# A change to a kernel

A Trainium2 kernel in raw Bass. Each change is traced through the code before it is run; then its result is given, and at the end why.

## The inputs

From the reference program:

~~~python
D_MODEL = 1024
BATCH = 1
SEQ = 1024
DEPTH = 1
DEC_BATCH = 8
DEC_SEQ = 16
PAST_LEN = 256
CHUNK = 64
HEAD_DIM = 64
D_MIX = D_MODEL
D_FOX = D_MIX // 4
H_FOX = D_FOX // HEAD_DIM
D_BAND = D_MIX // 4
H_BAND = D_BAND // HEAD_DIM
D_LRU = D_MIX // 2
LRU_BLOCKS = 8
LRU_BW = D_LRU // LRU_BLOCKS
LRU_CONV = 4
RGLRU_C = 8.0
BAND_PREV = 8
BAND_LEN = (BAND_PREV + 1) * CHUNK
BAND_KEEP = BAND_PREV * CHUNK
REL_CLIP = 128
N_REL = REL_CLIP + CHUNK
D_FF = 3 * D_MODEL
FFN_CONV = 3
FOX_QBLOCK = 128
RMS_EPS = 1e-6
NEG_INF = -1e30
ATTN_SCALE = HEAD_DIM ** -0.5
SPLIT_SIZES = (D_FOX, D_FOX, D_FOX, H_FOX, D_LRU, D_LRU, D_BAND, D_BAND, D_BAND)
N_IN = 3 * D_FOX + H_FOX + 2 * D_LRU + 3 * D_BAND
kernel_name = 'hybrid_streaming_encoder_step'
~~~

The reference program's inputs, by name, type and shape:

~~~text
x_prompt: float32 [1, 1024, 1024]
x_sample: float32 [8, 16, 1024]
cache_fox_k: float32 [1, 8, 256, 4, 64]
cache_fox_v: float32 [1, 8, 256, 4, 64]
cache_fox_logf: float32 [1, 8, 256, 4]
cache_band_k: float32 [1, 8, 256, 4, 64]
cache_band_v: float32 [1, 8, 256, 4, 64]
state_lru_h: float32 [1, 8, 512]
state_lru_conv: float32 [1, 8, 3, 512]
state_ffn_conv: float32 [1, 8, 2, 3072]
norm_g: float32 [1, 4, 1024]
w_in: float32 [1, 1024, 2564]
b_forget: float32 [1, 4]
lru_conv_w: float32 [1, 4, 512]
lru_conv_b: float32 [1, 512]
lru_wa: float32 [1, 8, 64, 64]
lru_ba: float32 [1, 512]
lru_wx: float32 [1, 8, 64, 64]
lru_bx: float32 [1, 512]
lru_lambda: float32 [1, 512]
rel_bias: float32 [1, 4, 192]
w_out: float32 [1, 1024, 1024]
w_up: float32 [1, 1024, 6144]
ffn_conv_w: float32 [1, 3, 3072]
ffn_conv_b: float32 [1, 3072]
w_down: float32 [1, 3072, 1024]
~~~

## The kernel

This version passes the check below. Parts that the changes do not touch are left out, as marked.

~~~python
from contextlib import ExitStack
import concourse.bass as bass
from concourse import mybir
F32 = mybir.dt.float32
F32R = mybir.dt.float32r
BF16 = mybir.dt.bfloat16
ALU = mybir.AluOpType
ACT = mybir.ActivationFunctionType
AX = mybir.AxisListType
P = 128
D = 1024
KD = D // P
SEQ = 1024
NPT = SEQ // P
NS, TS = 8, 16
T = SEQ + NS * TS
NT = T // P
CW = T // 3
PAST = 256
CHUNK, HD = 64, 64
H = 4
DH = H * HD
DL = 512
LT = DL // P
LCONV, FCONV = 4, 3
DFF = 3072
FT = DFF // P
FG = 2
NG = FT // FG
NREL = 192
BANDW = 640
EPS = 1e-6
QS = -(HD ** -0.5)
BIG = 1e30
START = 3e38
SK = PAST + TS
LH = LCONV - 1
LPAD = LH + SEQ + NS * (LH + TS)
LW = LPAD - LH
FH = FCONV - 1
FPAD = FH + SEQ + NS * (FH + TS)
FW = FPAD - FH
C_FQ, C_FK, C_FV, C_FA = 0, DH, 2 * DH, 3 * DH
C_X = 3 * DH + H
C_Y = C_X + DL
C_BQ = C_Y + DL
C_BK, C_BV = C_BQ + DH, C_BQ + 2 * DH
UNITS = [("x", C_X), ("x", C_X + 256), ("y", C_Y), ("y", C_Y + 256), ("fk", C_FK), ("fv", C_FV),
         ("bk", C_BK), ("bv", C_BV), ("fq", C_FQ), ("bq", C_BQ)]
KV = ("fk", "fv", "bk", "bv")
NU = len(UNITS)
MIX_OF_X = [0, 1, 6, 7]
def projection_outputs():
    outs = []
    for u, (kind, _) in enumerate(UNITS):
        first = {"x": 2 * u, "y": 2 * (u - 2)}.get(kind, 0)
        outs += [(kind, u, first + c) for c in range(3 if kind in KV else 2)]
    for j, after in enumerate(GATES_AFTER):
        at = outs.index(after) + 1
        outs[at:at] = [("gate_r", None, j), ("gate_i", None, j)]
    at = outs.index(("bv", 7, 2)) + 1
    outs[at:at] = [("fa", None, 0)]
    return outs
GATES_AFTER = [("y", 2, 1), ("fk", 4, 0), ("fv", 5, 1), ("bk", 6, 1)]
OUTS = projection_outputs()
NO = len(OUTS)
KV_OUTS = [n for n, out in enumerate(OUTS) if out[0] in KV]
def last_output(u):
    return max(n for n, o in enumerate(OUTS) if o[1] == u)
def attention_steps():
    fox = [("pf", h, i) for i in range(NPT) for h in range(H)]
    band = [("pb", h, i) for i in range(NPT) for h in range(H)]
    pairs = range(NS // 2)
    def with_keys(steps):
        n = len(steps) - 2 * len(pairs)
        mixed = [x for p in pairs for x in (("kt", p), steps[n + 2 * p], steps[n + 2 * p + 1])]
        return steps[:n] + mixed
    turns = {k: [(k, c) for c in range(3)] for k in ("kf", "kb")}
    return (turns["kf"] + fox[:20] + turns["kb"] + with_keys(fox[20:]) + [("sf", p) for p in pairs] + with_keys(band[:16]) + [("sb", p) for p in pairs]
            + band[16:])
STEPS = attention_steps()
NSTEP = len(STEPS)
REAL = [n for n, st in enumerate(STEPS) if st[0][0] != "k"]
COUNT = {n: r for r, n in enumerate(REAL)}
NREAL = len(REAL)
KEY_TURNS = [n for n, st in enumerate(STEPS) if st[0] == "kt"]
FIRST = {kind: min(n for n in REAL if STEPS[n][0] == kind) for kind in ("pf", "sf", "pb", "sb")}
LAST = {kind: max(n for n in REAL if STEPS[n][0] == kind) for kind in ("pf", "sf", "pb", "sb")}
REL_FILL_AT, SAMPLE_TABLES_AT, BAND_TABLES_AT = 9, 13, FIRST["sf"] - 12
OUT_SPLITS = [LAST["sb"] + 4 + 2 * q for q in range(6)]
def key_blocks(step):
    if step[0] == "pf":
        return 0, step[2] + 1
    first = max(0, step[2] - 4)
    return first, step[2] - first + 1
# ... lines 96 to 113 left out
STORES = stage_stores()
def stores_until(slot, s):
    return sum(len(STORES[q]) for q in range(s + 1) if q % 2 == slot)
def bank_of(q):
    return (6 + q) % 8
class Chain:
    def __init__(self, eng, sem):
        self.eng, self.sem, self.base, self.n = eng, sem, 0, 0
    def __call__(self, ins):
        self.n += 1
        ins.then_inc(self.sem, 1)
        self.eng.wait_ge(self.sem, self.base + self.n)
def encoder_step(nc, i, o):
    with ExitStack() as ctx:
        def sb(name, shape, dt=F32, stack=ctx):
            return stack.enter_context(nc.sbuf_tensor(name, shape, dt))
        def sem(name):
            return ctx.enter_context(nc.semaphore(name))
# ... lines 132 to 137 left out
        stat = sb("stat", [P, 320])
        logf = sb("logf", [P, NT, H])
        with ExitStack() as s:
            act_hi = sb("act_hi", [P, KD, T], F32R, s)
            act_lo = sb("act_lo", [P, KD, T], F32R, s)
# ... lines 143 to 158 left out
            w_hi = sb("w_hi", [P, 3, 2048], F32R, s)
            w_lo = sb("w_lo", [P, 3, 2048], F32R, s)
# ... lines 161 to 166 left out
        raw = sb("raw", [P, 2, 1024])
# ... lines 168 to 173 left out
            f_acc = sb("f_acc", [P, NT, D], F32, s)
# ... lines 175 to 202 left out
            x1 = sb("x1", [P, D], F32, s)
            y2 = sb("y2", [P, D], F32, s)
# ... lines 205 to 209 left out
        PS = ctx.enter_context(nc.psum_tensor("PS", [P, 8, 512], F32))
        x1_dram = nc.dram_tensor("x1_scratch", [T, D], F32, kind="Internal").ap()
        cum_dram = nc.dram_tensor("cum_scratch", [H, SEQ], F32, kind="Internal").ap()
        rel_dram = nc.dram_tensor("rel_scratch", [P, H * 384], F32, kind="Internal")
        kv_dram = {k + "_scr": nc.dram_tensor(k + "_scratch", [T, DH], F32, kind="Internal").ap() for k in ("bk", "bv")}
# ... lines 215 to 224 left out
        w_up = i["w_up"][0]
        w_down = i["w_down"][0]
        def rows_of(p_ap, s_ap, t):
            return p_ap[t * P:(t + 1) * P, :] if t < NPT else s_ap
        def tile_rows(ap, t0, n):
            return ap[t0 * P:(t0 + n) * P, :].rearrange("(c p) d -> p c d", p=P)
        def lru_const(k, j):
            return chan[:, 0, k * LT + j:k * LT + j + 1]
# ... lines 233 to 239 left out
        EPSC = 32
        RMIN, RSUM, RINV = 40, 42, 44
        SS1, SS2, SS3 = 48, 57, 66
        BF_ = 76
        BLK = 80
        TMP = 88
# ... lines 246 to 253 left out
        act_step = sem("act_step")
        dve_step = sem("dve_step")
# ... lines 256 to 260 left out
        lo_ready = sem("lo_ready")
        raw_loaded = [sem("raw_loaded0"), sem("raw_loaded1")]
        w_hi_ready = sem("w_hi_ready")
        w_lo_ready = sem("w_lo_ready")
# ... lines 265 to 313 left out
        mixed = sem("mixed")
# ... lines 315 to 317 left out
        y2_ready = sem("y2_ready")
        y2_turned = sem("y2_turned")
        x1_stored = sem("x1_stored")
        h2_hi = sem("h2_hi")
        h2_lo = sem("h2_lo")
        low_banks_free = sem("low_banks_free")
        high_banks_free = sem("high_banks_free")
        group_added = sem("group_added")
        gate_done = sem("gate_done")
        val_done = sem("val_done")
        gate_evac = sem("gate_evac")
# ... lines 329 to 334 left out
        added = sem("added")
# ... lines 336 to 341 left out
        stored = sem("stored")
        R_OUT = 2 * NU
        R_FFN = R_OUT + 8
        MIX_AHEAD = 3
        FIRST_SPLITS = (2, 3)
        def turned_x(t):
            b0 = 6 - 2 * (t % 2)
            return PS[:, b0:b0 + 2, :].rearrange("p b (k c) -> p (b k) c", c=P)
        block = ctx.enter_context(nc.Block())
        @block.sync
        def _(sp):
            for t in range(3):
                sp.dma_start(x_in[:, t, :], rows_of(xp, xs, t)).then_inc(x_loaded[t], 16)
                if t == 0:
                    sp.dma_start(gains[:, 0, :], i["norm_g"][0, 0:1, :].to_broadcast([P, D]))\
                      .then_inc(gain_loaded, 16)
            def load_half(r, dst, src):
                if r >= 2:
                    sp.wait_ge(w_lo_ready, r - 1)
                sp.dma_start(dst, src).then_inc(raw_loaded[r % 2], 16)
            def load_in(r):
                c0 = UNITS[r // 2][1]
                k0 = 4 * (r % 2)
                load_half(r, raw[:, r % 2, :].rearrange("p (k c) -> p k c", k=4),
                          w_in[k0 * P:(k0 + 4) * P, c0:c0 + 256].rearrange("(k p) c -> p k c", p=P))
            load_in(0)
            load_in(1)
            for t in range(3, NT):
                sp.wait_ge(y_ready, t - 2)
                sp.dma_start(x_in[:, t % 3, :], rows_of(xp, xs, t)).then_inc(x_loaded[t % 3], 16)
            for r in range(2, 2 * NU):
                load_in(r)
# ... lines 374 to 376 left out
            for q in range(8):
                r = R_OUT + q
                h, k0 = q // 4, 2 * (q % 4)
                load_half(r, raw[:, r % 2, :].rearrange("p (k c) -> p k c", k=2),
                          w_out[k0 * P:(k0 + 2) * P, h * 512:(h + 1) * 512].rearrange("(k p) c -> p k c", p=P))
            sp.wait_ge(y_ready, NT)
            for g in range(2):
                sp.dma_start(gains[:, g, :], i["norm_g"][0, 1 + g:2 + g, :].to_broadcast([P, D]))\
                  .then_inc(gain2_loaded, 16)
            for t in range(NT):
                if t == 0:
                    sp.wait_ge(att_out_used, NREAL)
                else:
                    sp.wait_ge(x1_ready, t)
                sp.dma_start(x_res[:, :], rows_of(xp, xs, t)).then_inc(res_loaded, 16)
            def load_group(g, r0):
                for c in range(FG):
                    for half in range(2):
                        r = 2 * c + half
                        sp.wait_ge(w_lo_ready, r0 + r - 1)
                        sp.dma_start(raw[:, r % 2, :].rearrange("p (k c) -> p k c", k=KD),
                                     w_up[:, bass.ds(g * (FG * P) + (half * DFF + c * P), P)]
                                     .rearrange("(k p) c -> p k c", p=P)).then_inc(raw_loaded[r % 2], 16)
                for k in range(FG):
                    sp.wait_ge(w_lo_ready, r0 + 4 + k - 1)
                    sp.dma_start(raw[:, k, :], w_down[bass.ds(g * (FG * P) + k * P, P), :])\
                      .then_inc(raw_loaded[k], 16)
            with sp.Fori(0, NG) as g:
                load_group(g, g * 6 + R_FFN)
            sp.wait_ge(y2_ready, NT)
            sp.dma_start(gains[:, 0, :], i["norm_g"][0, 3:4, :].to_broadcast([P, D])).then_inc(gain3_loaded, 16)
            sp.wait_ge(x1_stored, 16 * NT)
            sp.wait_ge(val_done, FT)
            sp.dma_start(x1_back[:, :, :], x1_dram.rearrange("(c p) d -> p c d", p=P)).then_inc(x1_loaded, 16)
            for t in range(NT):
                sp.wait_ge(y_final, t + 1)
                sp.dma_start(rows_of(yp, ys, t), f_acc[:, t, :]).then_inc(y_stored, 16)
            sp.wait_ge(y_stored, 16 * NT)
        @block.gpsimd
        def _(pool):
# ... lines 417 to 499 left out
            pool.wait_ge(rel_filled, 1)
            pool.dma_start(rel_dram.ap(), k_rows[:, 0:6, :].rearrange("p a b -> p (a b)")).then_inc(rel_stored, 16)
            pool.wait_ge(rel_stored, 16)
            pitch = H * 384
# ... lines 504 to 511 left out
            def load_cache_k(name):
                src = i[name][0].rearrange("b (k p) h d -> p b k (h d)", p=P)
                for half, dst in enumerate((cache_k_low, cache_k_high)):
                    pool.dma_start(dst[:, :, :, :], src[:, 4 * half:4 * half + 4]).then_inc(cache_k_loaded, 16)
            def load_cache_v(name):
                src = i[name][0].rearrange("b (k p) h d -> p b k (h d)", p=P)
                for half in range(2):
                    pool.dma_start(cache_v[:, 4 * half:4 * half + 4, :, :], src[:, 4 * half:4 * half + 4])\
                        .then_inc(cache_v_loaded, 16)
# ... lines 521 to 527 left out
            for t in range(NT):
                pool.wait_ge(x1_ready, t + 1)
                pool.dma_start(x1_dram[t * P:(t + 1) * P, :], x1[:, :]).then_inc(x1_stored, 16)
            pool.wait_ge(x1_loaded, 16)
            for t in range(NT):
                pool.wait_ge(f_normed, t + 1)
                pool.tensor_tensor(f_acc[:, t, :], f_acc[:, t, :], x1_back[:, t, :], ALU.add).then_inc(y_final, 1)
            pool.wait_ge(ffn_rows_ready, 6)
            pool.dma_start(o["ffn_conv_p"].rearrange("l b k c -> (l b k) c"), ffn_rows[0:FH, :]).then_inc(stored, 16)
# ... lines 537 to 539 left out
        def _(act):
            step = Chain(act, act_step)
            def norm_hi(t):
                act.wait_ge(x_turned, t + 1)
                act.activation(act_hi[:, :, t * P:(t + 1) * P], turned_x(t), ACT.Copy).then_inc(hi_ready, 1)
            def split_hi(r, dst):
                act.wait_ge(raw_loaded[r % 2], 16 * (r // 2 + 1))
                act.activation(dst, raw[:, r % 2, :], ACT.Copy).then_inc(w_hi_ready, 1)
            def split_unit_half(u, half):
                split_hi(2 * u + half, w_hi[:, u % 3, half * 1024:(half + 1) * 1024])
# ... lines 550 to 562 left out
            def split_unit(u):
                if u >= 3:
                    act.wait_ge(out_done, last_output(u - 3) + 1)
                for half in range(2):
                    split_unit_half(u, half)
            for u in range(1, 3):
                split_unit(u)
            act.wait_ge(fa_loaded, 16)
            act.activation(fa_hi[:, :, :], fa_raw[:, :, :], ACT.Copy).then_inc(fa_split, 1)
            staged = 0
            for n, (kind, u, j) in enumerate(OUTS):
                banks = PS[:, 3 * (n % 2):3 * (n % 2) + 3, :]
                if kind == "x":
                    act.wait_ge(out_done, n + 1)
                    act.activation(mix[:, MIX_OF_X[j], :].rearrange("p (b c) -> p b c", b=3), banks[:, :, 0:CW],
                                   ACT.Copy).then_inc(out_used, 1)
                    if j == 0:
                        act.wait_ge(chan_turned, 1)
# ... lines 581 to 612 left out
                elif kind in ("fq", "bq"):
# ... lines 614 to 617 left out
                    if kind == "fq" and j == 0:
                        act.wait_ge(state_turned, 1)
                        act.activation(state_rows[0:36, :], PS[0:36, 7, :], ACT.Copy).then_inc(rows_ready, 1)
                        act.wait_ge(fa_arg_ready, 1)
                        act.activation(stat[:, TMP + 72:TMP + 108], stat[:, TMP + 36:TMP + 72], ACT.Exp, scale=-1.0)\
# ... lines 623 to 630 left out
            def widths(n):
                st = STEPS[n]
                return SK if st[0][0] == "s" else P * key_blocks(st)[1]
            def turned_back(r):
                n = REAL[r]
                act.wait_ge(probs_turned, r + 1)
                if r >= 2:
                    act.wait_ge(att_out, r - 1)
                if r == 1:
                    act.wait_ge(stored, 16 * 6)
                w = 3 * P if STEPS[n][0][0] == "s" else widths(n)
                act.activation(probs_t[:, r % 2, 0:w], PS[:, 4:6, :].rearrange("p b c -> p (b c)")[:, 0:w], ACT.Copy)\
                   .then_inc(probs_t_ready, 1)
            def out_split(q):
                if q == 0:
                    act.wait_ge(att_out, COUNT[LAST["sb"]] + 1)
                split_hi(R_OUT + q, w_hi[:, q // 2, (q % 2) * 1024:(q % 2 + 1) * 1024])
            for r, n in enumerate(REAL):
                act.wait_ge(scores_used, n + 1)
                act.activation(probs[:, r % 2, 0:widths(n)], probs[:, r % 2, 0:widths(n)], ACT.Exp, scale=-1.0,
                               bias=stat[:, RMIN + r % 2:RMIN + r % 2 + 1],
                               accum_out=stat[:, RSUM + r % 2:RSUM + r % 2 + 1]).then_inc(exp_ready, 1)
                if r >= 1:
                    turned_back(r - 1)
# ... lines 655 to 658 left out
            def mix_hi(t):
                act.activation(act_hi[:, :, t * P:(t + 1) * P], mix[:, :, t * P:(t + 1) * P], ACT.Copy)\
                   .then_inc(hi_ready, 1)
            mix_hi(0)
            for q in (6, 7):
                split_hi(R_OUT + q, wx_hi[:, (q - 6) * 1024:(q - 5) * 1024])
            for t in range(1, MIX_AHEAD):
                mix_hi(t)
            def h2_half(t):
                act.wait_ge(y2_turned, t + 1)
                act.activation(act_hi[:, :, t * P:(t + 1) * P],
                               PS[:, 4:6, :].rearrange("p b (k c) -> p (b k) c", c=P), ACT.Copy).then_inc(h2_hi, 1)
            for t in range(NT):
                s0 = 2 * (t % 2)
                if t + MIX_AHEAD < NT:
                    mix_hi(t + MIX_AHEAD)
                act.wait_ge(mixed, t + 1)
                step(act.activation(PS[:, 6:8, :], PS[:, s0:s0 + 2, :], ACT.Square,
                                    accum_out=stat[:, SS1 + t:SS1 + t + 1]))
                act.activation(stat[:, SS1 + t:SS1 + t + 1], stat[:, SS1 + t:SS1 + t + 1], ACT.Sqrt, scale=1.0 / D,
                               bias=stat[:, EPSC:EPSC + 1]).then_inc(mix_sq, 1)
                act.wait_ge(x1_ready, t + 1)
                step(act.activation(PS[:, 6:8, :].rearrange("p b c -> p (b c)"), x1[:, :], ACT.Square,
                                    accum_out=stat[:, SS2 + t:SS2 + t + 1]))
                act.activation(stat[:, SS2 + t:SS2 + t + 1], stat[:, SS2 + t:SS2 + t + 1], ACT.Sqrt, scale=1.0 / D,
                               bias=stat[:, EPSC:EPSC + 1]).then_inc(x1_sq, 1)
                h2_half(t)
            def split_group_half(q, r0, k):
                act.wait_ge(raw_loaded[k % 2], q)
                act.activation(w_hi[:, k // 2, (k % 2) * 1024:(k % 2 + 1) * 1024], raw[:, k % 2, :], ACT.Copy)\
                   .then_inc(w_hi_ready, 1)
            def landed(g, k):
                return (g * 3 + (R_FFN // 2 + k // 2 + 1)) * 16
            act.wait_ge(mixed, NT)
            for k in range(6):
                split_group_half(landed(0, k), R_FFN, k)
            def ffn_tile(j, c):
                if c:
                    act.wait_ge(f_lo_ready, j)
                act.wait_ge(gate_done, j + 1)
                act.activation(gate_pad[:, FH:FH + 2 * CW].rearrange("p (b c) -> p b c", b=2), PS[:, 0:2, 0:CW],
                               ACT.Copy)
                act.activation(gate_pad[:, FH + 2 * CW:FH + SEQ], PS[:, 2, 0:SEQ - 2 * CW], ACT.Copy)
                act.activation(gate_pad[:, FH + SEQ:].rearrange("p (b c) -> p b c", b=NS)[:, :, FH:],
                               PS[:, 2, SEQ - 2 * CW:CW].rearrange("p (b c) -> p b c", b=NS), ACT.Copy)\
                   .then_inc(gate_evac, 1)
                act.wait_ge(fconv_ready, j + 1)
                act.activation(gate_conv[:, :], gate_conv[:, :], ACT.Gelu_apprx_tanh).then_inc(gelu_ready, 1)
            def ffn_hi(j, c):
                act.wait_ge(f_ready, j + 1)
                act.activation(f_hi[:, c, :], gate_pad[:, FH:FH + T], ACT.Copy).then_inc(f_hi_ready, 1)
            def ffn_group(g, more):
                for c in range(FG):
                    ffn_tile(g * FG + c, c)
                    ffn_hi(g * FG + c, c)
                    if more:
                        act.wait_ge(val_done, g * FG + (c + 1))
                        for half in range(2):
                            split_group_half(landed(g + 1, 2 * c + half), None, 2 * c + half)
                if more:
                    act.wait_ge(down_done, g * 18 + 18)
                    for k in range(4, 6):
                        split_group_half(landed(g + 1, k), None, k)
            with act.Fori(0, NG - 1) as g:
                ffn_group(g, True)
            ffn_group(NG - 1, False)
            def state_rows_out(c):
                act.wait_ge(ffn_turned, c + 1)
                act.activation(ffn_rows[:, c * 512:(c + 1) * 512], PS[0:18, bank_of(8 + c), :], ACT.Copy)\
                   .then_inc(ffn_rows_ready, 1)
            for t in range(NT):
                for c in range(6):
                    if t == (7 + c) // 2:
                        state_rows_out(c)
                act.wait_ge(added, 18 * NG + 2 * t + 2)
                step(act.activation(square3[:, :], f_acc[:, t, :], ACT.Square,
                                    accum_out=stat[:, SS3 + t:SS3 + t + 1]))
# ... lines 736 to 738 left out
        def _(dve):
            step = Chain(dve, dve_step)
            def subtract(out, a, hi):
                return dve.tensor_tensor(out, a, hi.bitcast(F32), ALU.subtract)
            def softplus_of_minus(out, z, e, n, tmp):
                q, q2, s = (stat[:, tmp + k * n:tmp + (k + 1) * n] for k in range(3))
                step(dve.tensor_scalar(q, e, 2.0, None, ALU.add))
                step(dve.reciprocal(q, q))
                step(dve.tensor_tensor(q, q, e, ALU.mult))
                step(dve.tensor_tensor(q2, q, q, ALU.mult))
                step(dve.tensor_scalar(s, q2, 1.0 / 17, None, ALU.mult))
                for k in (15, 13, 11, 9, 7, 5, 3):
                    step(dve.scalar_tensor_tensor(s, s, 1.0 / k, q2, ALU.add, ALU.mult))
                step(dve.scalar_tensor_tensor(s, s, 1.0, q, ALU.add, ALU.mult))
                step(dve.tensor_scalar(q, z, -1.0, 0.0, ALU.mult, ALU.max))
                return dve.scalar_tensor_tensor(out, s, 2.0, q, ALU.mult, ALU.add)
            def norm_lo(t):
                dve.wait_ge(hi_ready, t + 1)
                cols = slice(t * P, (t + 1) * P)
                subtract(act_lo[:, :, cols], turned_x(t), act_hi[:, :, cols]).then_inc(lo_ready, 1)
            def split_lo(r, hi, lo):
                dve.wait_ge(w_hi_ready, r + 1)
                subtract(lo, raw[:, r % 2, :], hi).then_inc(w_lo_ready, 1)
            def split_unit_half(u, half):
                cols = slice(half * 1024, (half + 1) * 1024)
                split_lo(2 * u + half, w_hi[:, u % 3, cols], w_lo[:, u % 3, cols])
# ... lines 765 to 778 left out
            def split_unit(u):
                for half in range(2):
                    split_unit_half(u, half)
# ... lines 782 to 857 left out
            def spread_queries(tile0):
                for h in range(H):
                    t, rows = h // 2, slice(64 * (h % 2), 64 * (h % 2) + 64)
                    last = dve.tensor_copy(q_blocks[rows, :, t, TS * h:TS * (h + 1)],
                                           mix[rows, tile0 + t, SEQ:T].rearrange("p (b c) -> p b c", b=NS))
                last.then_inc(q_blocks_ready, 1)
# ... lines 864 to 882 left out
            def fill_rel():
                dve.wait_ge(rel_loaded, 16)
                dve.memset(rel_rows[:, :, 127 + NREL:384], 0.0)
                dve.tensor_copy(rel_rows[:, :, 0:127], rel_rows[:, :, 127:128].to_broadcast([P, H, 127]))\
                   .then_inc(rel_filled, 1)
            def band_tables():
                dve.wait_ge(rel_skewed, 16 * (1 + 2 * H))
                step(dve.tensor_scalar(band_bias[:, :, BANDW - 256:], band_bias[:, :, BANDW - 256:], -1.0, None,
                                       ALU.mult))
                step(dve.tensor_copy(band_bias[:, :, 0:BANDW - 256],
                                     band_bias[:, :, BANDW - 256:BANDW - 255].to_broadcast([P, H, BANDW - 256])))
                dve.memset(band_bias[0:64, :, BANDW - CHUNK:], BIG)
                dve.memset(band_bias[64:P, :, 0:CHUNK], BIG)
                step(dve.tensor_scalar(band_bias_s[:, P:SK], band_bias_s[:, P:SK], -1.0, None, ALU.mult))
                step(dve.tensor_copy(band_bias_s[:, 0:P], band_bias_s[:, P:P + 1].to_broadcast([P, P])))
# ... lines 898 to 986 left out
            def mix_lo(t):
                cols = slice(t * P, (t + 1) * P)
                dve.wait_ge(hi_ready, NT + t + 1)
                subtract(act_lo[:, :, cols], mix[:, :, cols], act_hi[:, :, cols]).then_inc(lo_ready, 1)
            mix_lo(0)
            for q in (6, 7):
                half = slice((q - 6) * 1024, (q - 5) * 1024)
                split_lo(R_OUT + q, wx_hi[:, half], wx_lo[:, half])
            for t in range(1, MIX_AHEAD):
                mix_lo(t)
            dve.wait_ge(gain2_loaded, 32)
            for t in range(NT):
                if t + MIX_AHEAD < NT:
                    mix_lo(t + MIX_AHEAD)
                s0 = 2 * (t % 2)
                cols = slice(t * P, (t + 1) * P)
                dve.wait_ge(mix_sq, t + 1)
                inv = stat[:, SS1 + t:SS1 + t + 1]
                step(dve.reciprocal(inv, inv))
                if t >= 1:
                    dve.wait_ge(x1_stored, 16 * t)
                step(dve.scalar_tensor_tensor(x1[:, :], PS[:, s0:s0 + 2, :].rearrange("p b c -> p (b c)"), inv,
                                              gains[:, 0, :], ALU.mult, ALU.mult))
                dve.wait_ge(res_loaded, 16 * (t + 1))
                dve.tensor_tensor(x1[:, :], x1[:, :], x_res[:, :], ALU.add).then_inc(x1_ready, 1)
                dve.wait_ge(x1_sq, t + 1)
                inv = stat[:, SS2 + t:SS2 + t + 1]
                step(dve.reciprocal(inv, inv))
                dve.scalar_tensor_tensor(y2[:, :], x1[:, :], inv, gains[:, 1, :], ALU.mult, ALU.mult)\
                   .then_inc(y2_ready, 1)
                dve.wait_ge(h2_hi, t + 1)
                subtract(act_lo[:, :, cols], PS[:, 4:6, :].rearrange("p b (k c) -> p (b k) c", c=P), act_hi[:, :, cols])\
                    .then_inc(h2_lo, 1)
            dve.wait_ge(x1_stored, 16 * NT)
            dve.wait_ge(mixed, NT)
            for t in range(NT):
                for half in range(2):
                    dve.memset(f_acc[:, t, half * 512:(half + 1) * 512], 0.0).then_inc(added, 1)
            step(dve.memset(gate_pad[:, 0:FH], 0.0))
            def split_group_half(r, k):
                cols = slice((k % 2) * 1024, (k % 2 + 1) * 1024)
                dve.wait_ge(w_hi_ready, r + 1)
                subtract(w_lo[:, k // 2, cols], raw[:, k % 2, :], w_hi[:, k // 2, cols]).then_inc(w_lo_ready, 1)
            for k in range(6):
                split_group_half(R_FFN + k, k)
            fpitch = FH + TS
            pads = gate_pad[:, FH + SEQ:FPAD].rearrange("p (b c) -> p b c", b=NS)
            def ffn_tile(j, c):
                if c:
                    dve.wait_ge(f_lo_ready, j)
                dve.tensor_copy(pads[:, :, 0:FH], ffn_hist[:, :, :, bass.ds(j, 1)].rearrange("p b k a -> p b (k a)"))
                dve.wait_ge(gate_evac, j + 1)
                state = ffn_state[:, bass.ds(j, 1), :].rearrange("p a c -> p (a c)")
                dve.tensor_copy(state[:, 0:FH], gate_pad[:, SEQ:SEQ + FH])
                step(dve.tensor_copy(state[:, FH:].rearrange("p (b k) -> p b k", b=NS), pads[:, :, TS:]))
                step(dve.tensor_scalar(gate_conv[:, :], gate_pad[:, 0:FW], ffn_const[:, bass.ds(j, 1)],
                                       ffn_const[:, bass.ds(j + FCONV * FT, 1)], ALU.mult, ALU.add))
                step(dve.scalar_tensor_tensor(gate_conv[:, :], gate_pad[:, 1:1 + FW], ffn_const[:, bass.ds(j + FT, 1)],
                                              gate_conv[:, :], ALU.mult, ALU.add))
                dve.scalar_tensor_tensor(gate_conv[:, :], gate_pad[:, 2:2 + FW], ffn_const[:, bass.ds(j + 2 * FT, 1)],
                                         gate_conv[:, :], ALU.mult, ALU.add).then_inc(fconv_ready, 1)
                dve.wait_ge(val_done, j + 1)
                dve.wait_ge(gelu_ready, j + 1)
                dve.tensor_tensor(gate_pad[:, FH:FH + 2 * CW].rearrange("p (b c) -> p b c", b=2), PS[:, 3:5, 0:CW],
                                  gate_conv[:, 0:2 * CW].rearrange("p (b c) -> p b c", b=2), ALU.mult)
                dve.tensor_tensor(gate_pad[:, FH + 2 * CW:FH + SEQ], PS[:, 5, 0:SEQ - 2 * CW],
                                  gate_conv[:, 2 * CW:SEQ], ALU.mult)
                first = SEQ + FH
                dve.tensor_tensor(gate_pad[:, FH + SEQ:FH + T - TS].rearrange("p (b c) -> p b c", c=TS),
                                  PS[:, 5, SEQ - 2 * CW:CW - TS].rearrange("p (b c) -> p b c", c=TS),
                                  gate_conv[:, first:first + (NS - 1) * fpitch]
                                  .rearrange("p (b c) -> p b c", c=fpitch)[:, :, 0:TS], ALU.mult)
                dve.tensor_tensor(gate_pad[:, FH + T - TS:FH + T], PS[:, 5, CW - TS:CW],
                                  gate_conv[:, FW - TS:FW], ALU.mult).then_inc(f_ready, 1)
                dve.wait_ge(f_hi_ready, j + 1)
                subtract(f_lo[:, c, :], gate_pad[:, FH:FH + T], f_hi[:, c, :]).then_inc(f_lo_ready, 1)
            def add_output(g, q):
                dve.wait_ge(down_done, g * 18 + (q + 1))
                acc = f_acc[:, q // 2, (q % 2) * 512:(q % 2 + 1) * 512]
                dve.tensor_tensor(acc, acc, PS[:, bank_of(q), :], ALU.add).then_inc(added, 1)
            def ffn_tiles(g, more):
                for c in range(FG):
                    ffn_tile(g * FG + c, c)
                    if more:
                        for half in range(2):
                            split_group_half(g * 6 + (R_FFN + 6 + 2 * c + half), 2 * c + half)
# ... lines 1073 to 1084 left out
            def finish(t):
                dve.wait_ge(f_sq, t + 1)
                inv = stat[:, SS3 + t:SS3 + t + 1]
                step(dve.reciprocal(inv, inv))
                dve.scalar_tensor_tensor(f_acc[:, t, :], f_acc[:, t, :], inv, gains[:, 0, :],
                                         ALU.mult, ALU.mult).then_inc(f_normed, 1)
# ... lines 1091 to 1098 left out
        def _(pe):
            bank_cols = lambda b, w: PS[:, b, 0:w]
            def turn(out, in_, rows=P):
                return pe.transpose(out, in_, ident[0:rows, 0:rows])
            acts = (act_hi, act_lo)
            def channels_out(banks, w, width=P, chunks=range(3)):
                for n, (wp, ap) in enumerate(((0, 0), (0, 1), (1, 0))):
                    for k in range(KD):
                        for c in chunks:
                            last = pe.matmul(PS[0:width, banks + c, 0:CW], w(wp, k),
                                             acts[ap][:, k, c * CW:(c + 1) * CW],
                                             start=(n == 0 and k == 0), stop=(n == 2 and k == KD - 1))
                return last
            pe.wait_ge(consts_ready, 2)
            def turn_x(t):
                pe.wait_ge(y_ready, t + 1)
                if t >= 2:
                    pe.wait_ge(lo_ready, t - 1)
                for k in range(KD):
                    last = turn(turned_x(t)[:, k, :], y_in[:, t % 2, k * P:(k + 1) * P])
                last.then_inc(x_turned, 1)
            def first_output(j, c, last):
                pe.wait_ge(w_lo_ready, 2)
                pe.wait_ge(lo_ready, 3 * (c + 1))
                w0 = [w[:, 0, :].rearrange("p (k c) -> p k c", k=KD) for w in (w_hi, w_lo)]
                ins = channels_out(3 * j, lambda part, k: w0[part][:, k, j * P:(j + 1) * P], chunks=[c])
                if last:
                    ins.then_inc(out_done, 1)
# ... lines 1127 to 1256 left out
            def turn_probs(r):
                st, s = STEPS[REAL[r]], r % 2
                pe.wait_ge(probs_ready, r + 1)
                if r >= 1:
                    pe.wait_ge(probs_t_ready, r)
                blocks = (0, P, 512) if st[0][0] == "s" else [P * b for b in range(key_blocks(st)[1])]
                for b, c0 in enumerate(blocks):
                    last = turn(PS[:, 4 + b // 4, (b % 4) * P:(b % 4 + 1) * P], probs[:, s, c0:c0 + P])
                last.then_inc(probs_turned, 1)
# ... lines 1266 to 1313 left out
            def turn_y2(t):
                pe.wait_ge(y2_ready, t + 1)
                if t >= 1:
                    pe.wait_ge(h2_lo, t)
                for k in range(KD):
                    last = turn(PS[:, 4 + k // 4, (k % 4) * P:(k % 4 + 1) * P], y2[:, k * P:(k + 1) * P])
                last.then_inc(y2_turned, 1)
            def wout_tile(part, h, k):
                q = 2 * h + k // 4
                w = (w_hi, w_lo)[part][:, q, :] if q < 3 else (wx_hi, wx_lo)[part][:, :]
                return w[:, (k % 4) * 512:(k % 4 + 1) * 512]
            pe.wait_ge(att_out_used, NREAL)
            pe.wait_ge(w_lo_ready, R_OUT + 4)
            for t in range(NT):
                pe.wait_ge(lo_ready, NT + t + 1)
                if t >= 2:
                    pe.wait_ge(x1_ready, t - 1)
                for h in range(2):
                    if t == 0 and h == 1:
                        pe.wait_ge(w_lo_ready, R_OUT + 8)
                    for m, (ap, wp) in enumerate(((0, 0), (0, 1), (1, 0))):
                        for k in range(KD):
                            last = pe.matmul(PS[:, 2 * (t % 2) + h, :], acts[ap][:, k, t * P:(t + 1) * P],
                                             wout_tile(wp, h, k), start=(m == 0 and k == 0),
                                             stop=(m == 2 and k == KD - 1))
                last.then_inc(mixed, 1)
                if t >= 1:
                    turn_y2(t - 1)
            turn_y2(NT - 1)
            pe.wait_ge(h2_lo, NT)
            def down(g, q, ks):
                t, cols = q // 2, slice((q % 2) * 512, (q % 2 + 1) * 512)
                for k in ks:
                    for m, (fp, wp) in enumerate(((0, 0), (0, 1), (1, 0))):
                        w = (w_hi, w_lo)[wp][:, 2, :].rearrange("p (k c) -> p k c", k=FG)[:, k, cols]
                        last = pe.matmul(PS[:, bank_of(q), :], (f_hi, f_lo)[fp][:, k, t * P:(t + 1) * P], w,
                                         start=(k == 0 and m == 0), stop=(k == FG - 1 and m == 2))
                if ks[-1] == FG - 1:
                    last.then_inc(down_done, 1)
            def turn_states(c):
                pe.wait_ge(added, NG * 18 + (c + 1))
                for k in range(4):
                    last = turn(PS[0:18, bank_of(8 + c), k * P:(k + 1) * P], ffn_state[:, 4 * c + k, :])
                last.then_inc(ffn_turned, 1)
            def ffn_group(g, is_last):
                for c in range(FG):
                    j = g * FG + c
                    for half in range(2):
                        pe.wait_ge(w_lo_ready, g * 6 + (R_FFN + 2 * c + half + 1))
                        if c == 0:
                            pe.wait_ge(added, g * 18 + (13, 16)[half])
                        else:
                            pe.wait_ge((gate_evac, f_ready)[half], j)
                        w = [x[:, c, half * 1024:(half + 1) * 1024].rearrange("p (k c) -> p k c", k=KD)
                             for x in (w_hi, w_lo)]
                        channels_out(3 * half, lambda part, k: w[part][:, k, :])\
                            .then_inc((gate_done, val_done)[half], 1)
                pe.wait_ge(w_lo_ready, g * 6 + (R_FFN + 6))
                pe.wait_ge(f_lo_ready, g * FG + 1)
                pe.wait_ge(added, g * 18 + 18)
                for q in range(8):
                    if q == 2:
                        pe.wait_ge(gate_evac, g * FG + FG)
                    if q == 5:
                        pe.wait_ge(f_ready, g * FG + FG)
                    down(g, q, [0])
                pe.wait_ge(f_lo_ready, g * FG + FG)
                for q in range(8):
                    if is_last and q == 7:
                        turn_states(0)
                    down(g, q, [1])
                for q in range(8, 18):
                    if is_last and q - 7 < 6:
                        turn_states(q - 7)
                    if is_last and q - 8 < 6:
                        pe.wait_ge(ffn_rows_ready, q - 7)
                    pe.wait_ge(added, g * 18 + (18 + q - 7))
                    down(g, q, [0, 1])
            with pe.Fori(0, NG - 1) as g:
                ffn_group(g, False)
            ffn_group(NG - 1, True)
_NAMES = ["x_prompt", "x_sample", "cache_fox_k", "cache_fox_v", "cache_fox_logf", "cache_band_k", "cache_band_v",
          "state_lru_h", "state_lru_conv", "state_ffn_conv", "norm_g", "w_in", "b_forget", "lru_conv_w", "lru_conv_b",
          "lru_wa", "lru_ba", "lru_wx", "lru_bx", "lru_lambda", "rel_bias", "w_out", "w_up", "ffn_conv_w",
          "ffn_conv_b", "w_down"]
_KEEP = CHUNK * 8
_OUTPUTS = [("y_prompt", (1, SEQ, D)), ("y_sample", (NS, TS, D)),
# ... lines 1401 to 1408 left out
def kernel(**inputs):
# ... lines 1410 to 1414 left out
    for name in _NAMES:
        a = np.ascontiguousarray(inputs[name])
        arrays[f"in_{name}"] = a
        ins[name] = nc.dram_tensor(f"in_{name}", a.shape, mybir.dt.from_np(a.dtype), kind="ExternalInput").ap()
    for name, shape in _OUTPUTS:
        outs[name] = nc.dram_tensor(f"out_{name}", shape, F32, kind="ExternalOutput").ap()
# ... lines 1421 to 1424 left out
~~~

## The check

Each version is built for the chip and then run in the instruction-level simulator with its race detector on. The run must end, and the outputs must be finite and agree with the reference within bounds. A version can fail by a data race, a semaphore race, a deadlock, NaN or inf, wrong values, a read of memory that it has not written, or a refusal by the build. The simulator fills memory that was never written with NaN and refuses most reads of bytes that still belong to an earlier tile. The race detector takes semaphore waits and drains, with what follows from them, as order. Queue order serves between TensorE's matmuls and transposes, except in the row-tile case below; on another engine it does not order a compute instruction's write after an earlier compute instruction's read, whatever the distance. It also counts as data races, when nothing orders them, two engines on one PSUM bank and 32-partition quadrant, reads included; two matmuls from different row tiles of one tiling mode into one bank and quadrant; and two Pool instructions in which different Q7 cores both read or both write the same 16 partitions, the cores being counted from each operand's start partition. A wait on an engine's compute instruction covers its earlier compute instructions. Most reads of SBUF or PSUM bytes last written under another tensor's name are refused, padding included.

## Change 1, to the kernel above

~~~diff
--- before.py
+++ after.py
@@ -320,9 +320,7 @@
         x1_stored = sem("x1_stored")
         h2_hi = sem("h2_hi")
         h2_lo = sem("h2_lo")
-        low_banks_free = sem("low_banks_free")
-        high_banks_free = sem("high_banks_free")
-        group_added = sem("group_added")
+        low_half_mixed = sem("low_half_mixed")
         gate_done = sem("gate_done")
         val_done = sem("val_done")
         gate_evac = sem("gate_evac")
@@ -342,8 +340,11 @@
         stored = sem("stored")
         R_OUT = 2 * NU
         R_FFN = R_OUT + 8
+        ZERO_AT = 6
         MIX_AHEAD = 3
         FIRST_SPLITS = (2, 3)
+        def mixed_banks(t):
+            return 6 if t % 2 == 0 else 2
         def turned_x(t):
             b0 = 6 - 2 * (t % 2)
             return PS[:, b0:b0 + 2, :].rearrange("p b (k c) -> p (b k) c", c=P)
@@ -383,26 +384,28 @@
             for g in range(2):
                 sp.dma_start(gains[:, g, :], i["norm_g"][0, 1 + g:2 + g, :].to_broadcast([P, D]))\
                   .then_inc(gain2_loaded, 16)
+            def load_group_half(g, r0, k):
+                sp.wait_ge(w_lo_ready, r0 + k - 1)
+                if k < 2 * FG:
+                    sp.dma_start(raw[:, k % 2, :].rearrange("p (k c) -> p k c", k=KD),
+                                 w_up[:, bass.ds(g * (FG * P) + (k % 2 * DFF + k // 2 * P), P)]
+                                 .rearrange("(k p) c -> p k c", p=P)).then_inc(raw_loaded[k % 2], 16)
+                else:
+                    sp.dma_start(raw[:, k % 2, :], w_down[bass.ds(g * (FG * P) + (k - 2 * FG) * P, P), :])\
+                      .then_inc(raw_loaded[k % 2], 16)
+            for k in range(2):
+                load_group_half(0, R_FFN, k)
             for t in range(NT):
                 if t == 0:
                     sp.wait_ge(att_out_used, NREAL)
                 else:
                     sp.wait_ge(x1_ready, t)
                 sp.dma_start(x_res[:, :], rows_of(xp, xs, t)).then_inc(res_loaded, 16)
-            def load_group(g, r0):
-                for c in range(FG):
-                    for half in range(2):
-                        r = 2 * c + half
-                        sp.wait_ge(w_lo_ready, r0 + r - 1)
-                        sp.dma_start(raw[:, r % 2, :].rearrange("p (k c) -> p k c", k=KD),
-                                     w_up[:, bass.ds(g * (FG * P) + (half * DFF + c * P), P)]
-                                     .rearrange("(k p) c -> p k c", p=P)).then_inc(raw_loaded[r % 2], 16)
-                for k in range(FG):
-                    sp.wait_ge(w_lo_ready, r0 + 4 + k - 1)
-                    sp.dma_start(raw[:, k, :], w_down[bass.ds(g * (FG * P) + k * P, P), :])\
-                      .then_inc(raw_loaded[k], 16)
-            with sp.Fori(0, NG) as g:
-                load_group(g, g * 6 + R_FFN)
+            for k in range(2, 6):
+                load_group_half(0, R_FFN, k)
+            with sp.Fori(1, NG) as g:
+                for k in range(6):
+                    load_group_half(g, g * 6 + R_FFN, k)
             sp.wait_ge(y2_ready, NT)
             sp.dma_start(gains[:, 0, :], i["norm_g"][0, 3:4, :].to_broadcast([P, D])).then_inc(gain3_loaded, 16)
             sp.wait_ge(x1_stored, 16 * NT)
@@ -528,6 +531,10 @@
             for t in range(NT):
                 pool.wait_ge(x1_ready, t + 1)
                 pool.dma_start(x1_dram[t * P:(t + 1) * P, :], x1[:, :]).then_inc(x1_stored, 16)
+                if t == ZERO_AT:
+                    pool.wait_ge(lo_ready, 2 * NT)
+                    for q in range(2 * NT):
+                        pool.memset(f_acc[:, q // 2, (q % 2) * 512:(q % 2 + 1) * 512], 0.0).then_inc(added, 1)
             pool.wait_ge(x1_loaded, 16)
             for t in range(NT):
                 pool.wait_ge(f_normed, t + 1)
@@ -664,34 +671,40 @@
                 split_hi(R_OUT + q, wx_hi[:, (q - 6) * 1024:(q - 5) * 1024])
             for t in range(1, MIX_AHEAD):
                 mix_hi(t)
+            def split_group_half(q, k):
+                act.wait_ge(raw_loaded[k % 2], q)
+                act.activation(w_hi[:, k // 2, (k % 2) * 1024:(k % 2 + 1) * 1024], raw[:, k % 2, :], ACT.Copy)\
+                   .then_inc(w_hi_ready, 1)
+            def landed(g, k):
+                return (g * 3 + (R_FFN // 2 + k // 2 + 1)) * 16
             def h2_half(t):
                 act.wait_ge(y2_turned, t + 1)
                 act.activation(act_hi[:, :, t * P:(t + 1) * P],
                                PS[:, 4:6, :].rearrange("p b (k c) -> p (b k) c", c=P), ACT.Copy).then_inc(h2_hi, 1)
             for t in range(NT):
-                s0 = 2 * (t % 2)
+                s0 = mixed_banks(t)
                 if t + MIX_AHEAD < NT:
                     mix_hi(t + MIX_AHEAD)
+                if t == NT - 1:
+                    act.wait_ge(low_half_mixed, 1)
+                    for k in range(2):
+                        split_group_half(landed(0, k), k)
+                if t >= 1:
+                    act.wait_ge(x1_stored, 16 * t)
                 act.wait_ge(mixed, t + 1)
-                step(act.activation(PS[:, 6:8, :], PS[:, s0:s0 + 2, :], ACT.Square,
+                step(act.activation(x1[:, :], PS[:, s0:s0 + 2, :].rearrange("p b c -> p (b c)"), ACT.Square,
                                     accum_out=stat[:, SS1 + t:SS1 + t + 1]))
                 act.activation(stat[:, SS1 + t:SS1 + t + 1], stat[:, SS1 + t:SS1 + t + 1], ACT.Sqrt, scale=1.0 / D,
                                bias=stat[:, EPSC:EPSC + 1]).then_inc(mix_sq, 1)
+                if t >= 1:
+                    h2_half(t - 1)
                 act.wait_ge(x1_ready, t + 1)
-                step(act.activation(PS[:, 6:8, :].rearrange("p b c -> p (b c)"), x1[:, :], ACT.Square,
-                                    accum_out=stat[:, SS2 + t:SS2 + t + 1]))
+                step(act.activation(y2[:, :], x1[:, :], ACT.Square, accum_out=stat[:, SS2 + t:SS2 + t + 1]))
                 act.activation(stat[:, SS2 + t:SS2 + t + 1], stat[:, SS2 + t:SS2 + t + 1], ACT.Sqrt, scale=1.0 / D,
                                bias=stat[:, EPSC:EPSC + 1]).then_inc(x1_sq, 1)
-                h2_half(t)
-            def split_group_half(q, r0, k):
-                act.wait_ge(raw_loaded[k % 2], q)
-                act.activation(w_hi[:, k // 2, (k % 2) * 1024:(k % 2 + 1) * 1024], raw[:, k % 2, :], ACT.Copy)\
-                   .then_inc(w_hi_ready, 1)
-            def landed(g, k):
-                return (g * 3 + (R_FFN // 2 + k // 2 + 1)) * 16
-            act.wait_ge(mixed, NT)
-            for k in range(6):
-                split_group_half(landed(0, k), R_FFN, k)
+            h2_half(NT - 1)
+            for k in range(2, 6):
+                split_group_half(landed(0, k), k)
             def ffn_tile(j, c):
                 if c:
                     act.wait_ge(f_lo_ready, j)
@@ -714,11 +727,11 @@
                     if more:
                         act.wait_ge(val_done, g * FG + (c + 1))
                         for half in range(2):
-                            split_group_half(landed(g + 1, 2 * c + half), None, 2 * c + half)
+                            split_group_half(landed(g + 1, 2 * c + half), 2 * c + half)
                 if more:
                     act.wait_ge(down_done, g * 18 + 18)
                     for k in range(4, 6):
-                        split_group_half(landed(g + 1, k), None, k)
+                        split_group_half(landed(g + 1, k), k)
             with act.Fori(0, NG - 1) as g:
                 ffn_group(g, True)
             ffn_group(NG - 1, False)
@@ -995,40 +1008,42 @@
             for t in range(1, MIX_AHEAD):
                 mix_lo(t)
             dve.wait_ge(gain2_loaded, 32)
+            def split_group_half(r, k):
+                cols = slice((k % 2) * 1024, (k % 2 + 1) * 1024)
+                dve.wait_ge(w_hi_ready, r + 1)
+                subtract(w_lo[:, k // 2, cols], raw[:, k % 2, :], w_hi[:, k // 2, cols]).then_inc(w_lo_ready, 1)
+            def h2_lo_half(t):
+                cols = slice(t * P, (t + 1) * P)
+                dve.wait_ge(h2_hi, t + 1)
+                subtract(act_lo[:, :, cols], PS[:, 4:6, :].rearrange("p b (k c) -> p (b k) c", c=P), act_hi[:, :, cols])\
+                    .then_inc(h2_lo, 1)
             for t in range(NT):
                 if t + MIX_AHEAD < NT:
                     mix_lo(t + MIX_AHEAD)
-                s0 = 2 * (t % 2)
-                cols = slice(t * P, (t + 1) * P)
+                if t == NT - 1:
+                    for k in range(2):
+                        split_group_half(R_FFN + k, k)
+                s0 = mixed_banks(t)
                 dve.wait_ge(mix_sq, t + 1)
                 inv = stat[:, SS1 + t:SS1 + t + 1]
                 step(dve.reciprocal(inv, inv))
-                if t >= 1:
-                    dve.wait_ge(x1_stored, 16 * t)
                 step(dve.scalar_tensor_tensor(x1[:, :], PS[:, s0:s0 + 2, :].rearrange("p b c -> p (b c)"), inv,
                                               gains[:, 0, :], ALU.mult, ALU.mult))
                 dve.wait_ge(res_loaded, 16 * (t + 1))
                 dve.tensor_tensor(x1[:, :], x1[:, :], x_res[:, :], ALU.add).then_inc(x1_ready, 1)
+                if t >= 1:
+                    h2_lo_half(t - 1)
                 dve.wait_ge(x1_sq, t + 1)
                 inv = stat[:, SS2 + t:SS2 + t + 1]
                 step(dve.reciprocal(inv, inv))
                 dve.scalar_tensor_tensor(y2[:, :], x1[:, :], inv, gains[:, 1, :], ALU.mult, ALU.mult)\
                    .then_inc(y2_ready, 1)
-                dve.wait_ge(h2_hi, t + 1)
-                subtract(act_lo[:, :, cols], PS[:, 4:6, :].rearrange("p b (k c) -> p (b k) c", c=P), act_hi[:, :, cols])\
-                    .then_inc(h2_lo, 1)
+            h2_lo_half(NT - 1)
+            for k in range(2, 6):
+                split_group_half(R_FFN + k, k)
+            dve.wait_ge(added, 2 * NT)
             dve.wait_ge(x1_stored, 16 * NT)
-            dve.wait_ge(mixed, NT)
-            for t in range(NT):
-                for half in range(2):
-                    dve.memset(f_acc[:, t, half * 512:(half + 1) * 512], 0.0).then_inc(added, 1)
             step(dve.memset(gate_pad[:, 0:FH], 0.0))
-            def split_group_half(r, k):
-                cols = slice((k % 2) * 1024, (k % 2 + 1) * 1024)
-                dve.wait_ge(w_hi_ready, r + 1)
-                subtract(w_lo[:, k // 2, cols], raw[:, k % 2, :], w_hi[:, k // 2, cols]).then_inc(w_lo_ready, 1)
-            for k in range(6):
-                split_group_half(R_FFN + k, k)
             fpitch = FH + TS
             pads = gate_pad[:, FH + SEQ:FPAD].rearrange("p (b c) -> p b c", b=NS)
             def ffn_tile(j, c):
@@ -1333,14 +1348,27 @@
                         pe.wait_ge(w_lo_ready, R_OUT + 8)
                     for m, (ap, wp) in enumerate(((0, 0), (0, 1), (1, 0))):
                         for k in range(KD):
-                            last = pe.matmul(PS[:, 2 * (t % 2) + h, :], acts[ap][:, k, t * P:(t + 1) * P],
+                            last = pe.matmul(PS[:, mixed_banks(t) + h, :], acts[ap][:, k, t * P:(t + 1) * P],
                                              wout_tile(wp, h, k), start=(m == 0 and k == 0),
                                              stop=(m == 2 and k == KD - 1))
+                    if t == NT - 1 and h == 0:
+                        last.then_inc(low_half_mixed, 1)
                 last.then_inc(mixed, 1)
                 if t >= 1:
                     turn_y2(t - 1)
+            def up_product(c, half, chunks):
+                w = [x[:, c, half * 1024:(half + 1) * 1024].rearrange("p (k c) -> p k c", k=KD) for x in (w_hi, w_lo)]
+                return channels_out(3 * half, lambda part, k: w[part][:, k, :], chunks=chunks)
+            pe.wait_ge(h2_lo, 2 * NT // 3)
+            pe.wait_ge(w_lo_ready, R_FFN + 1)
+            up_product(0, 0, [0])
+            up_product(0, 0, [1])
             turn_y2(NT - 1)
+            pe.wait_ge(w_lo_ready, R_FFN + 2)
+            up_product(0, 1, [0])
             pe.wait_ge(h2_lo, NT)
+            up_product(0, 0, [2]).then_inc(gate_done, 1)
+            up_product(0, 1, [1, 2]).then_inc(val_done, 1)
             def down(g, q, ks):
                 t, cols = q // 2, slice((q % 2) * 512, (q % 2 + 1) * 512)
                 for k in ks:
@@ -1355,8 +1383,8 @@
                 for k in range(4):
                     last = turn(PS[0:18, bank_of(8 + c), k * P:(k + 1) * P], ffn_state[:, 4 * c + k, :])
                 last.then_inc(ffn_turned, 1)
-            def ffn_group(g, is_last):
-                for c in range(FG):
+            def ffn_group(g, tiles, is_last):
+                for c in tiles:
                     j = g * FG + c
                     for half in range(2):
                         pe.wait_ge(w_lo_ready, g * 6 + (R_FFN + 2 * c + half + 1))
@@ -1364,10 +1392,7 @@
                             pe.wait_ge(added, g * 18 + (13, 16)[half])
                         else:
                             pe.wait_ge((gate_evac, f_ready)[half], j)
-                        w = [x[:, c, half * 1024:(half + 1) * 1024].rearrange("p (k c) -> p k c", k=KD)
-                             for x in (w_hi, w_lo)]
-                        channels_out(3 * half, lambda part, k: w[part][:, k, :])\
-                            .then_inc((gate_done, val_done)[half], 1)
+                        up_product(c, half, range(3)).then_inc((gate_done, val_done)[half], 1)
                 pe.wait_ge(w_lo_ready, g * 6 + (R_FFN + 6))
                 pe.wait_ge(f_lo_ready, g * FG + 1)
                 pe.wait_ge(added, g * 18 + 18)
@@ -1389,9 +1414,10 @@
                         pe.wait_ge(ffn_rows_ready, q - 7)
                     pe.wait_ge(added, g * 18 + (18 + q - 7))
                     down(g, q, [0, 1])
-            with pe.Fori(0, NG - 1) as g:
-                ffn_group(g, False)
-            ffn_group(NG - 1, True)
+            ffn_group(0, range(1, FG), False)
+            with pe.Fori(1, NG - 1) as g:
+                ffn_group(g, range(FG), False)
+            ffn_group(NG - 1, range(FG), True)
 _NAMES = ["x_prompt", "x_sample", "cache_fox_k", "cache_fox_v", "cache_fox_logf", "cache_band_k", "cache_band_v",
           "state_lru_h", "state_lru_conv", "state_ffn_conv", "norm_g", "w_in", "b_forget", "lru_conv_w", "lru_conv_b",
           "lru_wa", "lru_ba", "lru_wx", "lru_bx", "lru_lambda", "rel_bias", "w_out", "w_up", "ffn_conv_w",
~~~

### Trace

1. The hunks in order:
 - Three semaphores are dropped and `low_half_mixed` is added.
 - `ZERO_AT = 6` and `mixed_banks(t)` are added: banks 6,7 for even t and 2,3 for odd t.
 - SP: `load_group_half` replaces `load_group`. Halves 0,1 of group 0 load into `raw` before the `x_res` loop.
 - Pool: the 18 `f_acc` memsets (`added`) move here, after the x1 store of t = 6.
 - ACT: group halves 0,1 split at t = 8. The first Square now writes `x1`, the second writes `y2`. The `x1_stored` wait moves here, and `h2_half` is delayed by one trip.
 - DVE: the same delay and early splits. The `x1_stored` and `mixed` waits and the memsets are rearranged.
 - PE: new mixed banks, and the first up product is peeled into chunks. `ffn_group` takes `tiles`.

2. Loads into `raw`. NU = 10, so R_OUT = 20 and R_FFN = 28. `load_group_half(0, 28, 0)` waits `w_lo_ready` >= 27, the reader of the previous even half; k = 1 waits 28. Both are reached by DVE's q = 6,7 splits before its loop. `landed(0, 0)` = (14 + 0 + 1)*16 = 240, the 15th load of parity 0. For k = 5 it is 17*16 and for group 1 k = 0 it is 18*16, which match. For k = 4,5 the source row (k - 2*FG)*P gives 0 and 128. The counts hold.

3. Could the early split overwrite w_out weights still in use? Halves 0,1 write `w_hi[:, 0, :]`. `wout_tile` uses slot q = 2*h + k//4, so slots 0 and 1 belong to h = 0 only. `low_half_mixed` is incremented on the last h = 0 matmul of t = 8, and ACT waits for it. DVE writes `w_lo` after `w_hi_ready`, which follows. Halves 2 to 5 come after `mixed` >= 9. The question closes.

4. Can that wait deadlock? PE reaches t = 8 h = 0 after `turn_y2(6)`, which needs `y2_ready` 7 and `h2_lo` 6. `h2_lo` 6 comes from `h2_lo_half(5)` in DVE's trip 6. `x1_ready` >= 7 is also from trip 6. None needs ACT's trip 8. At the start, `turn_y2(0)` follows `mixed` 2, ACT's trip 1 then does `h2_half(0)`, and DVE follows with `h2_lo_half(0)` after `x1_ready` 2. No cycle appears.

5. PSUM banks. Matmul t = 2 rewrites banks 6,7 after `x1_ready` >= 1, which follows both ACT's Square and DVE's multiply of t = 0. t = 3 rewrites 2,3 after `x1_ready` 2. `turn_y2` uses 4,5, and `turn_y2(t)` waits `h2_lo` >= t. The peeled products write banks 0 and 1 after `h2_lo` >= 6, which covers tiles 0 to 5 for columns 0..767. Bank 3 is written after `turn_y2(8)`, whose `y2_ready` 9 follows the bank 2,3 reads of t = 7. Bank 2 and banks 4,5 wait `h2_lo` 9. This is ordered.

6. New write to `y2` by ACT: `act.activation(y2[:, :], x1[:, :], ACT.Square, ...)`. Its earlier reader is PE's `turn_y2(t-1)`. In trip t, `h2_half(t-1)` waits `y2_turned` >= t before this Square. DVE then overwrites `y2` only after `x1_sq` t+1. Closed by `if t >= 1: h2_half(t - 1)`.

7. New write to `x1` by ACT: `act.activation(x1[:, :], PS[:, s0:s0 + 2, :]..., ACT.Square, ...)`. Readers of the old `x1`, for tile t-1, are the pool DMA, ACT's second Square, and DVE's `scalar_tensor_tensor(y2[:, :], x1[:, :], inv, gains[:, 1, :], ...)`. The DMA is covered by `x1_stored` >= 16*t, and ACT's own read by the `step` wait. Is DVE's read covered?
 - Trip t = 1: ACT finishes trip 0 by incrementing `x1_sq` to 1. It then runs `mix_hi(4)`, waits `x1_stored` >= 16, waits `mixed` >= 2, and writes `x1`.
 - DVE, once `x1_sq` is 1, does the reciprocal, waits its own step, reads `x1`, and increments `y2_ready` to 1.
 - `x1_stored` 16 comes from a DMA that waited only `x1_ready` >= 1, signalled before that read.
 - `mixed` 2 comes from PE's trip 1, which waited `lo_ready` >= 11. That is `mix_lo(1)`, done before DVE's loop. `turn_y2(0)`, the first wait on `y2_ready`, is issued after the matmul carrying `mixed` 2.
 So neither wait implies `y2_ready` 1.

8. Does a later trip differ? At t = 4, `mixed` 5 follows PE's `turn_y2(2)`, hence `y2_ready` 3, while the read of tile 3 signals `y2_ready` 4. `lo_ready` 14 and `x1_ready` 3 are older. At t = 8, ACT also waits `low_half_mixed` and `raw_loaded`. Those reach back to `y2_ready` 7 through `turn_y2(6)`, while tile 7's read signals 8. ACT's only wait that reaches this read is `y2_turned` >= t in `h2_half(t-1)`, placed after the `x1` write. The write after read is unordered in every trip from 1 to 8. Before the change ACT squared into `PS[:, 6:8, :]`, and `x1` was rewritten by DVE itself, with `step` calls in between, so this cross-engine pair is new.

9. Would the DMA delay hide it? The Trainium skill's DMA page puts about 2 µs of fixed cost on a transfer, so DVE's read probably ends first in time and the values may well come out right. That is time, not order, and the detector counts only the latter.

10. Pool memsets. `lo_ready` >= 18 means all mix tiles are split, and their `act_hi` copies came before. Whether `f_acc` lies over `mix` or over other buffers is in lines left out. `added` reaches 18 as before. PE's first wait on it (g = 0, c = 0) is peeled away, and `added` >= 18 still precedes `down`. DVE waits `added` >= 18 before accumulating. The `gate_pad` memset follows `h2_lo_half(8)`, which implies `y2_turned` 9 and so `mixed` 9.

11. PE counts: `gate_done` and `val_done` each get one increment for j = 0, `ffn_group(0, range(1, FG), False)` does c = 1, and `Fori(1, 11)` plus the last group follow. All 24 tiles are counted.

12. The build should accept this: fp32 ACT output to SBUF and Pool memset to SBUF are legal. The forecast is a data race on `x1`: ACT's Square of trip 1 against DVE's read for `y2` of trip 0. It is missing an order on every schedule and is met at the second tile, before any FFN product.

Verdict before the run: it fails with a data race (chance of passing: 5 in 100).

### Result

The version failed with a data race.

~~~text
RaceCondition: Single-core race (core 0)
WRITE(x1) without proper synchronization with prior op READ(x1) which is DVE instruction #650, but this WRITE is only synchronized with DVE instructions through #648.
Prior Instruction I-2410 : DVE TensorScalarPtr wait:S[dve_step]>=176 out=[dt.float32@y2_set:[[1024, 128], [1, 1024]]] in=[dt.float32@x1_set:[[1024, 128], [1, 1024]], dt.float32@stat_set+57:[[320, 128], [1, 1]], dt.float32@gains_set+1024:[[2048, 128], [1, 1024]]] op0=AluOpType.mult reverse0=False op1=AluOpType.mult reverse1=False apply_transpose=False is_tensor_scalar_addr=False is_scalar_tensor_tensor=True is_tensor_tensor_scan=False negate_second_output=False  update:S[y2_ready]++1
Current Instruction I-1033 : ACT Activation wait:S[mixed]>=2 out=[dt.float32@x1_set:[[1024, 128], [1, 1024]], dt.float32@stat_set+49:[[320, 128], [1, 1]]] in=[dt.float32@PS_set+1024:[[4096, 128], [1, 1024]], 0, 1, 0] func=ActivationFunctionType.Square  update:S[act_step]++1
~~~

## Trying a fix

Step 7 found it: I-1033 is ACT's Square into `x1` at t = 1 (`mixed` >= 2), and I-2410 is DVE instruction 650, whose `y2_ready` increment nothing awaits; order reaches only 648. ACT needs `y2_ready` >= t before that write, in every trip from 1 to 8.

~~~diff
--- before.py
+++ after.py
@@ -692,4 +692,5 @@
                 if t >= 1:
                     act.wait_ge(x1_stored, 16 * t)
+                    act.wait_ge(y2_ready, t)
                 act.wait_ge(mixed, t + 1)
                 step(act.activation(x1[:, :], PS[:, s0:s0 + 2, :].rearrange("p b c -> p (b c)"), ACT.Square,
~~~

DVE signals `y2_ready` t after `x1_sq` t, which ACT gave in trip t-1, so no cycle forms. Increment t+1 needs `x1_sq` t+1, hence follows the new wait. The `y2` write is already behind `y2_turned`. What remains is layout in left-out lines: the earlier Pool memsets of `f_acc`, and ACT's first `gate_pad` write, which no longer follows `x1_stored` 144 through `added`. Either could show a hidden race, though a pass is more likely. Chance of passing: 77 in 100.

The patched version failed with a data race.

~~~text
RaceCondition: Single-core race (core 0)
WRITE(gate_pad) without proper synchronization with prior op READ(x1) that updates x1_stored to 144, but this WRITE only waited on x1_stored >= 128. The prior op is SDMA packets on SWDGE queue 0 (qPoolDynamic) engines 0,1,2,3,4,5,6,7,8,9,10,11,12,13,14,15 (#80 on engine 0).
Prior Instruction I-400 :  PL DMACopy wait:S[x1_ready]>=9 out=[dt.float32@x1_scratch_set+1048576:[[1024, 128], [1, 1024]]] in=[dt.float32@x1_set:[[1024, 128], [1, 1024]]] queue=qPoolDynamic mode=Copy oob_is_err=True cce_op=AluOpType.bypass single_packet=False ant_dge_precooked=False  update:S[x1_stored]+=16
Current Instruction I-1156 : ACT Activation wait:S[gate_done]>=R[Activation_tmp_1153] out=[dt.float32@gate_pad_set+2:[[1170, 128], [1, 768]]] in=[dt.float32@PS_set:[[4096, 128], [512, 2], [1, 384]], 0, 1, 0] func=ActivationFunctionType.Copy 
~~~

### A second try, on top of the first

The first fault is gone; another that it hid now shows. I-400 is Pool's DMA of `x1` for t = 8, raising `x1_stored` to 144. I-1156 is ACT's first copy into `gate_pad`, whose bytes evidently share `x1`'s space; ACT's last `x1_stored` wait is 16*8 = 128. Formerly PE's `added` >= 13 preceded `gate_done`, and DVE's memsets counted there followed `x1_stored` >= 144. The change moved the memsets to Pool and peeled the first product, so `gate_done` 1 follows only `h2_lo` 9 and weight splits. ACT needs 144 before its FFN writes. DVE keeps its own wait before the `gate_pad` memset, and `f_hi` follows `f_ready` from DVE. A wait on ACT, before the loop, leaves the peeled product early; a PE wait would hold it back.

~~~diff
--- before.py
+++ after.py
@@ -707,4 +707,5 @@
             for k in range(2, 6):
                 split_group_half(landed(0, k), k)
+            act.wait_ge(x1_stored, 16 * NT)
             def ffn_tile(j, c):
                 if c:
~~~

The DMA of t = 8 now completes before any ACT write to `gate_pad`. It needs only `x1_ready` 9 and Pool's memsets, which need `lo_ready` 18; none depends on ACT's FFN, so no cycle forms, and 144 is the final count. Reads of `y2` by PE precede `gate_done`. The remaining risk is another overlay in the left-out lines, or an order once carried by `added`, met later in the run. Chance of passing: 85 in 100.

The patched version passed the check.

The run confirms both waits together: neither race is reported and no later one appeared, though the patched version was not run on a chip. The patch cures both faults and keeps the change's early products and moved memsets. In the first try, "nothing awaits" is too wide: `pe.wait_ge(y2_ready, t + 1)` awaits it. In the second, "a PE wait would hold it back" fails for one before `up_product(0, 0, [2])`, which leaves chunks 0 and 1 early.

## Why change 1 failed

The deciding rule is the check's: semaphore waits and drains, with what follows from them, give order. Before the change ACT never wrote `x1` in the printed lines. DVE did, and the wait of its own `step(dve.reciprocal(inv, inv))` covered its earlier read.

The second fault follows the same rule across two names. A write into space that another tensor has used must be ordered after every earlier use of those bytes, on each engine, here also a DMA's read, whose end its full completion count shows.

The hazard is real on a chip too: the Trainium skill's architecture overview says that the engines run in parallel and synchronise only through semaphores. Whether a given run would corrupt a value was not tried.

The trace in hindsight. The forecast was right, and by the real cause of the first message. Step 7 decided it, and it holds.

Step 8 is false in "ACT's only wait that reaches this read is `y2_turned` >= t". `act.wait_ge(x1_ready, t + 1)` in the same trip reaches it too, since DVE raises that count after tile t-1's read. Both waits stand after the write, so the finding holds.

Step 9's "DVE's read probably ends first in time" is a guess. It counts only the fixed 2 µs, while the 512 KiB store adds about 1.2 µs by the DMA page's fit, and DVE's read also waits for ACT's squaring and root.

Step 10 left `f_acc`'s placement to unprinted lines, and no message settles it. It noted that PE's first wait on `added` is peeled away, but did not follow what that wait had given ACT. The run of the first try showed that gap as a second race, on `gate_pad`, and the patched version closes it with `act.wait_ge(x1_stored, 16 * NT)`.

To carry over. When an engine's throwaway output is moved into a live buffer, list every reader of the old contents on each engine and check that a wait placed before the new write covers each one; a DMA's completion says nothing of a compute read issued beside it. When a wait is peeled away or its increments move to another engine, follow what it ordered on the engines further down, buffers under other names included.
